# A change to a kernel

A Trainium2 kernel in raw Bass. Each change is traced through the code before it is run; then its result is given, and at the end why.

## The inputs

From the reference program:

~~~python
D_MODEL = 1024
BATCH = 1
SEQ = 1024
DEPTH = 2
DEC_BATCH = 8
DEC_SEQ = 1
PAST_LEN = 4096
PAGE_SIZE = 128
HEAD_DIM = 64
N_A_LAYERS = (DEPTH + 1) // 2
N_C_LAYERS = DEPTH // 2
A_HEADS = 8
A_KV = 2
A_REP = A_HEADS // A_KV
A_Q = A_HEADS * HEAD_DIM
A_KVW = A_KV * HEAD_DIM
A_GATE = 3 * A_HEADS
CMP_LEN = 32
CMP_STRIDE = 16
SEL_BLOCK = 64
SEL_TOPK = 16
WIN_A = 512
NSA_QBLK = 64
FORCE_BONUS = 1000.0
B_WIDTH = D_MODEL // 2
B_GROUP = 16
B_GROUPS = B_WIDTH // B_GROUP
B_STATE = 64
DT_MIN = 1e-3
DT_MAX = 1e-1
IN_A = A_Q + 6 * A_KVW + A_GATE + B_WIDTH
C_HEADS = D_MODEL // HEAD_DIM
C_KV = 2
C_REP = C_HEADS // C_KV
WIN_C = 128
IN_C = (C_HEADS + 2 * C_KV) * HEAD_DIM
NUM_BUCKETS = 32
MAX_DISTANCE = 128
BIAS_HEADS = D_MODEL // HEAD_DIM
D_FF = 2816
CONV_W = 3
EPS = 1e-6
kernel_name = 'hybrid_nsa_s5_swa_convffn_step'
~~~

The reference program's inputs, by name, type and shape:

~~~text
x_prompt: float32 [1, 1024, 1024]
x_sample: float32 [8, 1, 1024]
cache_nsa_cmp: float32 [1, 320, 128, 2, 2, 64]
cache_nsa_sel: float32 [1, 320, 128, 2, 2, 64]
cache_nsa_win: float32 [1, 8, 512, 2, 2, 64]
state_s5_re: float32 [1, 8, 32, 64]
state_s5_im: float32 [1, 8, 32, 64]
cache_swa: float32 [1, 8, 128, 2, 2, 64]
state_ffn_conv: float32 [2, 8, 2, 2816]
page_table: int32 [8, 32]
rel_bias: float32 [32, 16]
norm_mix: float32 [2, 1024]
norm_ffn: float32 [2, 1024]
a_w_in: float32 [1, 1024, 1816]
a_w_out: float32 [1, 1024, 1024]
nsa_q_gain: float32 [1, 64]
nsa_k_gain: float32 [1, 64]
nsa_cmp_pos: float32 [1, 2, 32, 64]
nsa_cmp_w1: float32 [1, 2, 2048, 64]
nsa_cmp_w2: float32 [1, 2, 64, 64]
s5_a_re: float32 [1, 32, 64]
s5_a_im: float32 [1, 32, 64]
s5_log_dt: float32 [1, 32]
s5_b_re: float32 [1, 32, 64, 16]
s5_b_im: float32 [1, 32, 64, 16]
s5_c_re: float32 [1, 32, 16, 64]
s5_c_im: float32 [1, 32, 16, 64]
s5_d: float32 [1, 512]
s5_w_glu: float32 [1, 512, 512]
s5_b_glu: float32 [1, 512]
c_w_in: float32 [1, 1024, 1280]
c_w_out: float32 [1, 1024, 1024]
c_q_gain: float32 [1, 64]
c_k_gain: float32 [1, 64]
c_sinks: float32 [1, 16]
ffn_w_up: float32 [2, 1024, 2816]
ffn_w_gate: float32 [2, 1024, 2816]
ffn_conv_w: float32 [2, 3, 2816]
ffn_conv_b: float32 [2, 2816]
ffn_w_down: float32 [2, 2816, 1024]
~~~

## The kernel

This version passes the check below. Parts that the changes do not touch are left out, as marked.

~~~python
from contextlib import ExitStack
import numpy as np
import concourse.bass as bass
from concourse import mybir
F32 = mybir.dt.float32
F32R = mybir.dt.float32r
U32 = mybir.dt.uint32
I32 = mybir.dt.int32
ALU = mybir.AluOpType
ACT = mybir.ActivationFunctionType
AX = mybir.AxisListType.X
P = 128
D = 1024
KD = D // P
# ... lines 15 to 20 left out
HD = 64
AH, G = 8, 2
CHD = 16
DFF = 2816
KF = DFF // P
# ... lines 26 to 31 left out
GRP, CG, NS = 32, 16, 64
L = 8
NC = T // L
QG = 8
NCK = T // 16 - 1
NCS = PAST // 16 - 1
C_MIX, C_FFN, C_D, C_BGLU, C_CB, C_GAIN, C_POS, C_CW = 0, 16, 32, 36, 40, 84, 88, 120
N_COLA = 120
N_CW = 3 * KF
O_TOEP, O_WIN, O_SWA, O_SEL = 0, 384, 896, 1024
N_OH = 1024 + 129
class Chain:
    def __init__(self, eng, sem):
        self.eng, self.sem, self.n = eng, sem, 0
    def __call__(self, ins):
        self.n += 1
        ins.then_inc(self.sem, 1)
        self.eng.wait_ge(self.sem, self.n)
# ... lines 50 to 53 left out
    def sem(self, name):
        self.n += 1
        self.live.append(self.nc.alloc_semaphore(name=f"{name}_{self.n}"))
        return self.live[-1]
# ... lines 58 to 61 left out
    def sb(self, st, name, shape, dt=F32):
        self.n += 1
        return st.enter_context(self.nc.sbuf_tensor(f"{name}_{self.n}", shape, dt))
def bc(ap, dims):
    return bass.AP(ap.tensor, ap.offset, [list(ap.ap[0])] + [list(d) for d in dims])
def stage_setup(k):
    nc = k.nc
    with ExitStack() as st:
        rows = k.sb(st, "rows", [P, 3, P])
# ... lines 71 to 78 left out
        s_tr, s_trc, s_rep, s_bias, s_biasc = (k.sem(n) for n in (
            "transposed", "transposed_out", "tab_repeated", "bias_made", "bias_out"))
# ... lines 81 to 100 left out
        with nc.Block() as block:
            def copy_job(eng, j):
                src = k.ps[:, j % 4, :]
                copy = eng.tensor_copy if eng is nc.vector else eng.copy
                if j < 2 * KD:
                    copy(k.hT[:, j // 2, (j % 2) * 512:(j % 2) * 512 + 512], src).then_inc(s_trc[j % 2], 1)
                elif j == 2 * KD:
                    copy(k.hT[:, :, T:TA], src[:, 0:KD * NB].rearrange("p (f b) -> p f b", b=NB)).then_inc(s_trc[j % 2], 1)
                elif j == 2 * KD + 1:
                    copy(k.cols[:, 0:N_COLA], src[:, 0:N_COLA]).then_inc(s_trc[j % 2], 1)
                else:
                    c0 = C_CW + (j - 2 * KD - 2) * N_CW
                    copy(k.cols[:, c0:c0 + N_CW], src[:, 0:N_CW]).then_inc(s_trc[j % 2], 1)
            @block.gpsimd
            def _(pool):
                pool.memset(k.ident[:, :], 0.0).then_inc(s_zero, 1)
# ... lines 117 to 203 left out
def stage_norm(k, xs, gain_col, first):
    nc = k.nc
    with ExitStack() as st:
# ... lines 207 to 212 left out
        with nc.Block() as block:
# ... lines 214 to 217 left out
            def _(act):
                def high(j):
                    c, f = spans[j]
                    act.wait_ge(s_xn, j + 1)
                    act.copy(xs.hi[:, f, c * CH:(c + 1) * CH], xn[:, j % 4, :]).then_inc(s_hi, 1)
# ... lines 223 to 266 left out
def stage_split(k, xs, tiles, first):
    nc = k.nc
    s_hi = k.sem("split_high")
    with nc.Block() as block:
# ... lines 271 to 274 left out
        def _(act):
            for m, t in enumerate(tiles):
                act.copy(xs.hi[:, m, :], t).then_inc(s_hi, 1)
# ... lines 278 to 287 left out
class FirstWeights:
    def __init__(self, k, st, sources, kt=KD):
        self.raw = k.sb(st, "w_raw", [P, 2, kt, P])
        self.s_in = [k.sem("weights_in0"), k.sem("weights_in1")]
        self.sources = sources
    def start(self, sp):
        for slot, src in enumerate(self.sources):
            sp.dma_start(self.raw[:, slot, :, :], src).then_inc(self.s_in[slot], 16)
# ... lines 296 to 298 left out
class WeightRing:
    def __init__(self, k, st, first, kt=KD):
        self.raw, self.s_in = first.raw, first.s_in
        self.parts = Split(k, st, "w", [P, 2, kt, P])
        self.s_hi, self.s_lo, self.s_prod = k.sem("weights_high"), k.sem("weights_low"), k.sem("product_ready")
    def load(self, sp, j, slot, turn, src, kt, width=P):
        sp.wait_ge(self.s_lo, j + 1)
        sp.dma_start(self.raw[:, slot, 0:kt, 0:width], src).then_inc(self.s_in[slot], 16)
    def high(self, act, j, slot, turn, kt, width=P):
        act.wait_ge(self.s_in[slot], turn * 16 + 16)
        act.wait_ge(self.s_prod, j * NCH + NCH)
        act.copy(self.parts.hi[:, slot, 0:kt, 0:width], self.raw[:, slot, 0:kt, 0:width]).then_inc(self.s_hi, 1)
# ... lines 311 to 423 left out
def stage_ffn(k, layer, xs, stT, hlast, first):
# ... lines 425 to 433 left out
    with ExitStack() as st:
# ... lines 435 to 441 left out
        def loop(eng, p, body_up, body_down, start=0):
# ... lines 443 to 450 left out
        with nc.Block() as block:
            def rows(w, n, r0=0, nr=D):
# ... lines 453 to 489 left out
            def _(act):
                for p, (f0, nf) in enumerate(parts):
                    j0, turn0 = base[p], base[p] // 2
                    def up(it, next_kt):
                        ring.high(act, it * 2 + (j0 + 1), 1, it + turn0, KD)
                        for c in range(NCH):
# ... lines 496 to 498 left out
                            act.copy(hb[:, 2 + c * CH:2 + (c + 1) * CH], k.ps[:, c, 0:CH]).then_inc(s_h, 1)
# ... lines 500 to 503 left out
                        act.copy(hid.hi[:, bass.ds(it, 1), :], z[:, :].unsqueeze(1)).then_inc(s_hi, 1)
# ... lines 505 to 621 left out
def stage_rows(k, kv, tok, stok, stores, first=None):
# ... lines 623 to 625 left out
    with ExitStack() as st:
        s_tr, s_out, s_store = (k.sem(x) for x in ("rows_transposed", "rows_out", "rows_stored"))
        with nc.Block() as block:
            def take(eng, par):
                for j, (n, h) in enumerate(jobs):
                    if j % 2 != par:
                        continue
                    eng.wait_ge(s_tr, j + 1)
                    src = k.ps[:, j % 8, :]
                    copy = eng.copy if par else eng.tensor_copy
                    if h < 2:
                        copy(tok[:, 4 * h:4 * h + 4, n, :], src.rearrange("p (t f) -> p t f", t=4)).then_inc(s_out[par], 1)
                    else:
                        copy(stok[:, n, :], src[0:NB, 0:P]).then_inc(s_out[par], 1)
# ... lines 640 to 647 left out
            def _(pe):
                for j, (n, h) in enumerate(jobs):
                    if j >= 8:
                        pe.wait_ge(s_out[j % 2], (j - 8) // 2 + 1)
                    if h < 2:
                        for t in range(4):
                            c0 = (4 * h + t) * P
# ... lines 655 to 669 left out
def stage_finish(k):
    nc = k.nc
    jobs = [(t, h) for t in range(TT + 1) for h in range(2)]
    with ExitStack() as st:
        out = k.sb(st, "yrows", [P, 3, D])
        s_tr, s_c0, s_c1, s_y = (k.sem(x) for x in ("y_transposed", "y_out_dve", "y_out_act", "y_stored0"))
        s_y = [s_y, k.sem("y_stored1"), k.sem("y_stored2")]
        with nc.Block() as block:
            def take(eng, par, sem):
                for t in range(TT + 1):
                    j = 2 * t + par
                    eng.wait_ge(s_tr, j + 1)
                    if t >= 3:
                        eng.wait_ge(s_y[t % 3], 16 * (t // 3))
                    n = P if t < TT else NB
                    copy = eng.copy if par else eng.tensor_copy
                    copy(out[0:n, t % 3, par * 512:par * 512 + 512], k.ps[0:n, j % 8, :]).then_inc(sem, 1)
# ... lines 687 to 713 left out
def stage_attend(k, qT, n_heads, branches, oT, gates, space=None):
# ... lines 715 to 735 left out
    with ExitStack() as st:
# ... lines 737 to 747 left out
        s_btab, s_mask0, s_mask, s_sc, s_max, s_exp, s_tr, s_pv, s_o, s_dve, s_sink, s_esink, s_norm = (k.sem(x) for x in (
            "btab_in", "mask_zeroed", "masks_made", "scores_ready", "max_ready", "probs_ready", "probsT_psum",
            "values_done", "heads_out", "dve_step", "sink_ready", "esink_ready", "probs_scaled"))
# ... lines 751 to 753 left out
        def q_tile(i, odd):
            rows = slice(odd * HD, (odd + 1) * HD)
# ... lines 756 to 759 left out
        with nc.Block() as block:
# ... lines 761 to 785 left out
            def _(pe):
                for t in range(n + 5):
                    if t < n:
# ... lines 789 to 795 left out
                        w, c0 = width(t), key_tiles(t)[0] * P
# ... lines 797 to 816 left out
                    if 0 <= t - 4 < n:
# ... lines 818 to 826 left out
                        for x, kti in enumerate(kts):
                            rows = NCK if width(u) == NCK else P
# ... lines 829 to 911 left out
            def _(act):
                def split_queries(i):
# ... lines 914 to 918 left out
                    act.copy(even_dst(0), even).then_inc(s_qh, 1)
                    act.copy(odd_dst(0), odd).then_inc(s_qh, 1)
                    act.copy(qh[HD:P, :, :], odd).then_inc(s_qh, 1)
                split_queries(0)
                for t in range(n + 5):
                    if t < n and t % per_tile == 4 and tasks[t][0] + 1 < TT:
                        split_queries(tasks[t][0] + 1)
                    for gi in steps[t]:
# ... lines 927 to 935 left out
                        act.copy(dst, src).then_inc(s_pt, 1)
# ... lines 937 to 960 left out
def stage_split_keys(k, pairs):
    nc = k.nc
    s_hi = k.sem("keys_high")
    with nc.Block() as block:
        @block.scalar
        def _(act):
            for dst, src in pairs:
                w = src.shape[-1]
                for g in range(G):
                    for half in range(2):
                        act.copy(dst.hi[half * HD:(half + 1) * HD, g, 0:w], src[g * HD:(g + 1) * HD, :]).then_inc(s_hi, 1)
        @block.vector
        def _(dve):
            n = 0
            for dst, src in pairs:
# ... lines 976 to 979 left out
                for g in range(G):
                    rows = slice(g * HD, (g + 1) * HD)
# ... lines 982 to 986 left out
def stage_conv_state(k, layer, stT):
    nc = k.nc
    state, out = k.i["state_ffn_conv"][layer], k.o["ffn_conv_sample"][layer]
    with ExitStack() as st:
        rows = k.sb(st, "state_rows", [2 * NB, DFF])
        s_in, s_pass, s_tr = k.sem("state_in"), k.sem("state_passed"), k.sem("state_transposed")
        with nc.Block() as block:
            @block.sync
            def _(sp):
                sp.dma_start(rows[:, :], state.rearrange("b j f -> (b j) f")).then_inc(s_in, 16)
# ... lines 997 to 999 left out
            def _(pe):
                pe.wait_ge(s_in, 16)
# ... lines 1002 to 1008 left out
def stage_conv_rows(k, layer, hlast):
    nc = k.nc
    with ExitStack() as st:
        rows = k.sb(st, "last_rows", [10, KF, P])
        s_tr, s_out, s_st = k.sem("last_transposed"), k.sem("last_out"), k.sem("last_stored")
        with nc.Block() as block:
# ... lines 1015 to 1028 left out
            def _(sp):
                sp.wait_ge(s_out, -(-KF // 4))
                sp.dma_start(k.o["ffn_conv_prompt"][layer, 0], rows[0:2, :, :].rearrange("r f c -> r (f c)")).then_inc(s_st, 16)
                sp.dma_start(k.o["ffn_conv_sample"][layer, :, 1, :], rows[2:10, :, :].rearrange("r f c -> r (f c)")).then_inc(s_st, 16)
# ... lines 1033 to 1070 left out
def stage_swa_sample(k, qT, stok, oT):
# ... lines 1072 to 1075 left out
    with ExitStack() as st:
        kv = k.sb(st, "swa_rows", [P, NB, 4 * HD])
# ... lines 1078 to 1083 left out
        s_in, s_q0, s_q, s_tr, s_kT, s_sc, s_dve, s_act, s_pTp, s_pT, s_o, s_sink = (k.sem(x) for x in (
            "swa_in", "swa_q_zeroed", "swa_q_ready", "swa_transposed", "swa_kT_ready", "swa_scores", "swa_dve",
            "swa_exp", "swa_pT_psum", "swa_pT_ready", "swa_values", "swa_sink_in"))
        with nc.Block() as block:
            @block.sync
            def _(sp):
                sp.dma_start(kv[0:127, :, :], cache[:, 1:128, :].rearrange("b t c -> t b c")).then_inc(s_in, 16)
                sp.dma_start(kv[127:128, :, :], new[:, 127:128, :].rearrange("b t c -> t b c")).then_inc(s_in, 16)
# ... lines 1092 to 1131 left out
            def _(pe):
                pe.wait_ge(s_in, 32)
# ... lines 1134 to 1143 left out
                pe.transpose(k.ps[:, 3, 0:P], pr[:, :], k.ident[:, :]).then_inc(s_pTp, 1)
                pe.wait_ge(s_pT, 1)
                for b in range(NB):
                    for g in range(G):
                        c0 = b * CHD + g * 8
                        ins = pe.matmul(k.ps[0:HD, 4, c0:c0 + 8], kv[:, b, P + g * HD:P + (g + 1) * HD],
                                        pT[:, c0:c0 + 8], start=True, stop=True)
                ins.then_inc(s_o, 1)
class S5Tensors:
    def __init__(self, k, space):
# ... lines 1154 to 1156 left out
        self.c1, self.c2 = new("c1", GRP * CG), new("c2", GRP * CG)
        self.wb1, self.wb2 = new("wb1", GRP, CG), new("wb2", GRP, CG)
        self.h1, self.h2 = new("h1", 256), new("h2", 256)
        self.pr, self.pi = new("pr", L + 1, GRP), new("pi", L + 1, GRP)
# ... lines 1161 to 1165 left out
class S5Params:
    def __init__(self, k, s, space):
# ... lines 1168 to 1170 left out
        self.ar_rows = ar_rows = carve(2, P, rows=GRP)
        self.c_rows = c_rows = carve(2, 4, P)
        self.h_rows = h_rows = carve(2, 2, P)
        self.b1, self.b2, self.tmp = carve(GRP, CG), carve(GRP, CG), carve(GRP, CG)
        self.names = ("logdt dt ar ai x mag th kk r rc c s m den am1 wr wi t1 t2").split()
        self.v = {n: carve(GRP) for n in self.names}
        self.s_rows, self.s_b, self.s_tr, self.s_dve, self.s_act, self.s_sw0, self.s_sw = (k.sem(x) for x in (
            "s5_rows_in", "s5_b_in", "s5_transposed", "s5_dve", "s5_act", "swap_zeroed", "swap_made"))
# ... lines 1179 to 1181 left out
        for n, name in enumerate(("s5_a_re", "s5_a_im")):
            row_loads += [(ar_rows[:, n, half * NS:(half + 1) * NS], i[name][0]) for half in range(2)]
# ... lines 1184 to 1192 left out
        for dst, src in row_loads:
# ... lines 1194 to 1209 left out
    def tensor(self, pe):
        k, ar_rows, c_rows, h_rows = self.k, self.ar_rows, self.c_rows, self.h_rows
        s_rows, s_tr, row_loads = self.s_rows, self.s_tr, self.row_loads
        pe.wait_ge(s_rows, 16 * len(row_loads))
        for n in range(2):
            pe.transpose(k.ps[:, 0, n * GRP:(n + 1) * GRP], ar_rows[:, n, :], k.ident[0:GRP, 0:GRP])
            for a in range(4):
                pe.transpose(k.ps[:, 1 + n, a * P:(a + 1) * P], c_rows[:, n, a, :], k.ident[:, :])
            for a in range(2):
                ins = pe.transpose(k.ps[:, 3 + n, a * P:(a + 1) * P], h_rows[:, n, a, :], k.ident[:, :])
        ins.then_inc(s_tr, 1)
        pe.wait_ge(self.s_dve, 8)
    def vector(self, dve):
        k, s, v, names, b1, b2, tmp = self.k, self.s, self.v, self.names, self.b1, self.b2, self.tmp
        s_b, s_tr, s_dve, s_act = self.s_b, self.s_tr, self.s_dve, self.s_act
# ... lines 1225 to 1289 left out
        for n in range(1, L):
# ... lines 1291 to 1298 left out
        wr, wi = (bc(v[n][:, :], [[1, GRP], [0, CG]]) for n in ("wr", "wi"))
# ... lines 1300 to 1306 left out
    def scalar(self, act, m):
# ... lines 1308 to 1311 left out
        if m == 4:
            act.wait_ge(s.angles, 1)
            act.activation(v["mag"][:, :], v["x"][:, :], ACT.Exp).then_inc(s_act, 1)
            act.activation(s.mag8[:, :], v["x"][:, :], ACT.Exp, scale=float(L)).then_inc(s_act, 1)
# ... lines 1316 to 1319 left out
def stage_s5_quarter(k, s, qd, u):
    nc = k.nc
    g0 = qd * QG
    NU = NC + NB
    with ExitStack() as st:
        big = lambda name: k.sb(st, name, [P, QG, P])
        ur = k.sb(st, "u_by_step", [P, L, NC])
        U = k.sb(st, "U", [P, QG, NU])
        V, V2, Q, Q2 = big("V"), big("V2"), big("Q"), big("Q2")
        Pm, Pm2, cos, sin = big("Pm"), big("Pm2"), big("cos"), big("sin")
        t1, xr, G = big("t1"), big("xr"), big("G")
        km = k.sb(st, "kernels", [P, P])
        Tm = k.sb(st, "Tm", [P, L, P])
        Tg = k.sb(st, "Tg", [P, QG, P])
        ys = k.sb(st, "y_samples", [CG, QG, NB])
        yb = k.sb(st, "y_samples_back", [P, NB])
        s_Tg = k.sem("T_grouped")
        gcos, gsin, Y, yback = V, V2, xr, ur
        s_ur, s_uw, s_u0, s_u, s_dve, s_tz, s_v, s_q, s_qc, s_km, s_kmc, s_T = (k.sem(x) for x in (
            "u_by_step_ready", "u_written", "u_zeroed", "u_in", "s5q_dve", "T_zeroed", "V_ready", "Q_psum", "Q_ready",
            "kernels_psum", "kernels_ready", "T_in"))
        s_x, s_g, s_y, s_yc, s_yw, s_yb, s_ysp, s_ysc, s_hs = (k.sem(x) for x in (
            "X_ready", "G_ready", "Y_psum", "Y_out", "Y_written", "Y_back", "ys_psum", "ys_ready", "hs_ready"))
        gs = slice(g0, g0 + QG)
        power = lambda t, n, step: bass.AP(t[:, n, g0:g0 + 1].tensor, t[:, n, g0:g0 + 1].offset,
                                           [list(t[:, n, g0:g0 + 1].ap[0]), [1, QG], [step * GRP, L], [0, CG]])
        chan = lambda ap: bc(ap, [[CG, QG], [0, L], [1, CG]])
        wb1, wb2 = chan(s.wb1[:, g0:g0 + 1, 0:1]), chan(s.wb2[:, g0:g0 + 1, 0:1])
        c1, c2 = chan(s.c1[:, g0 * CG:g0 * CG + 1]), chan(s.c2[:, g0 * CG:g0 * CG + 1])
        four = lambda t: t[:, :, :].rearrange("p g (j c) -> p g j c", c=CG)
        with nc.Block() as block:
            @block.scalar
            def _(act):
                act.copy(ur[:, :, :], u[:, 0:T].rearrange("p (n j) -> p j n", j=L)).then_inc(s_ur, 1)
                for b in range(4):
                    act.wait_ge(s_q, b + 1)
                    dst = (Q, Q2)[b // 2][:, 4 * (b % 2):4 * (b % 2) + 4, :]
                    act.copy(dst, k.ps[:, b, :].rearrange("p (g m) -> p g m", g=4)).then_inc(s_qc, 1)
                act.wait_ge(s_km, 1)
                act.copy(km[:, :], k.ps[:, 4, 0:P]).then_inc(s_kmc, 1)
                act.wait_ge(s_T, 16 * 36)
                act.copy(Tg[:, :, :].rearrange("p g (j c) -> p g j c", c=CG),
                         Tm[:, :, :].rearrange("p j (g c) -> p g j c", c=CG)).then_inc(s_Tg, 1)
                for b in range(2):
                    act.wait_ge(s_y, b + 1)
                    act.copy(Y[:, 4 * b:4 * b + 4, :], k.ps[:, 5 + b, :].rearrange("p (g n) -> p g n", g=4)).then_inc(s_yc, 1)
                act.wait_ge(s_ysp, 1)
                act.copy(ys[:, :, :], k.ps[0:CG, 7, 0:QG * NB].rearrange("p (g b) -> p g b", b=NB)).then_inc(s_ysc, 1)
            @block.sync
            def _(sp):
                sp.wait_ge(s_ur, 1)
                sp.dma_start(k.d_u[:, 0:L * NC], ur[:, :, :].rearrange("p j n -> p (j n)")).then_inc(s_uw, 16)
                sp.dma_start(k.d_u[:, L * NC:], u[:, T:TA]).then_inc(s_uw, 16)
                sp.wait_ge(s_uw, 32)
                sp.wait_ge(s_u0, 1)
                steps = k.d_u[:, 0:L * NC].rearrange("(g c) (j n) -> c g j n", c=CG, j=L)
                for j in range(L):
                    sp.dma_start(U[j * CG:(j + 1) * CG, :, 0:NC], steps[:, :, j, :]).then_inc(s_u, 16)
                sp.dma_start(U[(L - 1) * CG:L * CG, :, NC:NU],
                             k.d_u[:, L * NC:].rearrange("(g c) b -> c g b", c=CG)).then_inc(s_u, 16)
                sp.wait_ge(s_kmc, 1)
                sp.wait_ge(s_tz, 1)
                for jp in range(L):
                    for j in range(jp, L):
                        r = (L - 1 - (j - jp)) * CG
                        sp.dma_start(Tm[jp * CG:(jp + 1) * CG, j, :], km[r:r + CG, :]).then_inc(s_T, 16)
                sp.wait_ge(s_yc, 2)
                sp.dma_start(k.d_y, Y[:, :, :].rearrange("p g n -> p (g n)")).then_inc(s_yw, 16)
                sp.wait_ge(s_ysc, 1)
                sp.dma_start(k.d_ys.rearrange("(g c) b -> c g b", c=CG), ys[:, :, :]).then_inc(s_yw, 16)
                sp.wait_ge(s_yw, 32)
                back = k.d_y.rearrange("(j c) (g n) -> c g j n", c=CG, g=QG)
                for g in range(QG):
                    sp.dma_start(yback[g * CG:(g + 1) * CG, :, :], back[:, g, :, :]).then_inc(s_yb, 16)
                sp.dma_start(yb[:, :], k.d_ys).then_inc(s_yb, 16)
                sp.wait_ge(s_yb, 16 * (QG + 1))
                sp.wait_ge(s_T, 16 * 36)
            @block.vector
            def _(dve):
                link = Chain(dve, s_dve)
                dve.memset(U[:, :, NC:NU], 0.0).then_inc(s_u0, 1)
                dve.memset(Tm[:, :, :], 0.0).then_inc(s_tz, 1)
                def combine(out, pa, xa, pb_, xb, op):
                    link(dve.tensor_tensor(four(out), pa, xa, ALU.mult))
                    link(dve.tensor_tensor(four(t1), pb_, xb, ALU.mult))
                    link(dve.tensor_tensor(four(out), four(out), four(t1), op))
                r7, i7 = power(s.pr, L - 1, -1), power(s.pi, L - 1, -1)
                combine(V, r7, wb1, i7, wb2, ALU.add)
                dve.sem_inc(s_v, 1)
                combine(V2, i7, wb1, r7, wb2, ALU.subtract)
                dve.sem_inc(s_v, 1)
# ... lines 1411 to 1460 left out
                up = u[:, 0:T].rearrange("p (n j) -> p n j", j=L)
# ... lines 1462 to 1466 left out
            def _(pe):
                for b in range(4):
                    pe.wait_ge(s_v, b // 2 + 1)
                    for g in range(4):
                        src = (V, V2)[b // 2][:, 4 * (b % 2) + g, :]
                        ins = pe.transpose(k.ps[:, b, g * P:(g + 1) * P], src, k.ident[:, :])
                    ins.then_inc(s_q, 1)
                for g in range(QG):
                    ins = pe.matmul(k.ps[:, 4, g * CG:(g + 1) * CG], V[:, g, :], s.c1[:, (g0 + g) * CG:(g0 + g + 1) * CG],
                                    start=True, stop=True)
                ins.then_inc(s_km, 1)
                pe.wait_ge(s_qc, 4)
                pe.wait_ge(s_kmc, 1)
                pe.wait_ge(s_u, 16 * (L + 1))
                for g in range(QG):
                    pe.matmul(k.ps[:, g // 3, (g % 3) * NU:(g % 3 + 1) * NU], Q[:, g, :], U[:, g, :], start=True, stop=True)
                for g in range(QG):
                    ins = pe.matmul(k.ps[:, 3 + g // 4, (g % 4) * NC:(g % 4 + 1) * NC], Q2[:, g, :], U[:, g, 0:NC],
                                    start=True, stop=True)
                ins.then_inc(s_x, 1)
                pe.wait_ge(s_Tg, 1)
                pe.wait_ge(s_g, 1)
                for g in range(QG):
                    out = k.ps[:, 5 + g // 4, (g % 4) * NC:(g % 4 + 1) * NC]
                    pe.matmul(out, Tg[:, g, :], U[:, g, 0:NC], start=True, stop=False)
                    pe.matmul(out[:, 1:NC], Pm[:, g, :], gcos[:, g, 0:NC - 1], start=False, stop=False)
                    ins = pe.matmul(out[:, 1:NC], Pm2[:, g, :], gsin[:, g, 0:NC - 1], start=False, stop=True)
                    if g % 4 == 3:
                        ins.then_inc(s_y, 1)
                pe.wait_ge(s_hs, 1)
                for g in range(QG):
                    ins = pe.matmul(k.ps[0:CG, 7, g * NB:(g + 1) * NB], s.c1[:, (g0 + g) * CG:(g0 + g + 1) * CG],
                                    s.hnew[:, :, g0 + g], start=True, stop=True)
                ins.then_inc(s_ysp, 1)
def stage_s5_states(k, s):
    nc, o = k.nc, k.o
    with ExitStack() as st:
        fp = k.sb(st, "fin_rows", [GRP, P])
        hs = k.sb(st, "hs_rows", [P, 2, P])
        s_tr, s_c, s_w = k.sem("fin_psum"), k.sem("fin_out"), k.sem("fin_stored")
        with nc.Block() as block:
            @block.tensor
            def _(pe):
                pe.matmul(k.ps[0:GRP, 0, 0:P], s.fin_c[:, :], k.ident[:, :], start=True, stop=False)
                pe.matmul(k.ps[0:GRP, 0, 0:P], s.fin_s[:, :], s.swap[:, :], start=False, stop=True)
                h = s.hnew[:, :, :].rearrange("p b g -> p (b g)")
                pe.transpose(k.ps[:, 1, 0:P], h[:, 0:P], k.ident[:, :])
                pe.transpose(k.ps[:, 1, P:2 * P], h[:, P:2 * P], k.ident[:, :]).then_inc(s_tr, 1)
# ... lines 1515 to 1553 left out
def stage_gates(k, gT, gates):
    nc = k.nc
    with ExitStack() as st:
        gs = k.sb(st, "gates_rows", [NB, 24])
        s_tr, s_c, s_w = k.sem("gates_psum"), k.sem("gates_out"), k.sem("gates_moved")
        with nc.Block() as block:
            @block.tensor
            def _(pe):
                for t in range(TT):
                    pe.transpose(k.ps[:, 0, t * 24:(t + 1) * 24], gT[:, t * P:(t + 1) * P], k.ident[0:24, 0:24])
                pe.transpose(k.ps[0:NB, 0, 192:216], gT[:, T:TA], k.ident[0:24, 0:24]).then_inc(s_tr, 1)
# ... lines 1565 to 1576 left out
class CompressWeights:
    def __init__(self, k, st, w2):
# ... lines 1579 to 1583 left out
        for kv in range(2):
            w1 = i["nsa_cmp_w1"][0, kv]
            for r in range(2):
                half = w1[r * 1024:(r + 1) * 1024, :]
                loads.append((w1s[:, kv, :, r * HD:(r + 1) * HD], half.rearrange("(a p) h -> p a h", p=P)))
                for g in range(2):
                    loads.append((w1p[g * HD:(g + 1) * HD, kv, :, r * HD:(r + 1) * HD],
                                  half.rearrange("(s d) h -> d s h", d=HD)))
            loads.append((w2[:, kv, :], i["nsa_cmp_w2"][0, kv]))
    def start(self, sp):
        for dst, src in self.loads:
            sp.dma_start(dst, src).then_inc(self.s_w, 16)
def stage_compress_prompt(k, cw, w2, posb, kvT, kc, vc):
    nc, i = k.nc, k.i
    with ExitStack() as st:
# ... lines 1599 to 1603 left out
        with nc.Block() as block:
# ... lines 1605 to 1608 left out
            def _(pe):
                pe.wait_ge(s_w, 16 * len(loads))
                for kv in range(2):
                    for r in range(2):
                        for a in range(8):
                            c = C_POS + kv * 16 + r * 8 + a
                            ins = pe.matmul(k.ps[0:HD, 7, kv:kv + 1], w1s[:, kv, a, r * HD:(r + 1) * HD],
                                            k.cols[:, c:c + 1], start=(r == 0 and a == 0), stop=(r == 1 and a == 7))
                for x in range(4):
                    kv, g = x // 2, x % 2
                    gr = slice(g * HD, (g + 1) * HD)
                    for s in range(16):
                        ins = pe.matmul(k.ps[:, x, 0:64], w1p[gr, kv, s, :], kvT[gr, kv, s:T:16],
                                        start=(s == 0), stop=(s == 15))
                    ins.then_inc(s_u, 1)
                for x in range(4):
                    kv, g = x // 2, x % 2
                    pe.wait_ge(s_g, x + 1)
                    if kv == 0:
# ... lines 1628 to 1634 left out
            def _(act):
                for x in range(4):
                    act.wait_ge(s_u, x + 1)
                    act.copy(t1[:, x, 0:NCK], k.ps[HD:P, x, 1:64]).then_inc(s_t, 1)
# ... lines 1639 to 1680 left out
def stage_window_sample(k, qb, oacc, move):
# ... lines 1682 to 1684 left out
    with ExitStack() as st:
        kv = k.sb(st, "win_rows", [P, NB, 4, 4 * HD])
# ... lines 1687 to 1690 left out
        s_in = [k.sem(f"win_in{b}") for b in range(NB)]
        s_moved = k.sem("moved")
        s_tr, s_kT, s_qk, s_dve, s_p, s_pTp, s_pT, s_o = (k.sem(x) for x in (
            "win_tr", "win_kT_ready", "win_qk", "win_dve", "win_probs", "win_pT_psum", "win_pT_ready", "win_o"))
        with nc.Block() as block:
            @block.sync
            def _(sp):
                for b in range(NB):
                    sp.dma_start(kv[0:127, b, :, :].rearrange("p j c -> p (j c)"),
                                 cache[b, 1:509, :].rearrange("(p j) c -> p (j c)", j=4)).then_inc(s_in[b], 16)
                    sp.dma_start(kv[127:128, b, 0:3, :], cache[b:b + 1, 509:512, :]).then_inc(s_in[b], 16)
                    sp.dma_start(kv[127:128, b, 3, :], new[b:b + 1, 511, :]).then_inc(s_in[b], 16)
# ... lines 1703 to 1705 left out
            def _(pe):
                for b in range(NB + 1):
                    if b < NB:
                        if b >= 2:
                            pe.wait_ge(s_kT, b - 1)
                        pe.wait_ge(s_in[b], 48)
                        for j in range(4):
                            ins = pe.transpose(k.ps[:, b % 2, j * P:(j + 1) * P], kv[:, b, j, 0:P], k.ident[:, :])
# ... lines 1714 to 1719 left out
                for j in range(4):
                    ins = pe.transpose(k.ps[:, 3, j * 64:(j + 1) * 64], sc[:, j * P:(j + 1) * P], k.ident[0:64, 0:64])
                ins.then_inc(s_pTp, 1)
                pe.wait_ge(s_pT, 1)
                for b in range(NB):
                    for g in range(G):
                        c0 = b * AH + g * 4
                        for j in range(4):
                            ins = pe.matmul(k.ps[0:HD, 4, c0:c0 + 4], kv[:, b, j, P + g * HD:P + (g + 1) * HD],
                                            pT[:, j, c0:c0 + 4], start=(j == 0), stop=(j == 3))
# ... lines 1730 to 1750 left out
def stage_index(k, idx):
    nc, i = k.nc, k.i
    with ExitStack() as st:
# ... lines 1754 to 1757 left out
        s_in, s_c, s_t, s_tc, s_x, s_one = (k.sem(x) for x in (
            "pages_in", "pages_float", "pages_tr", "pagesT_ready", "idx_psum", "pagesT_ones"))
        with nc.Block() as block:
            @block.sync
            def _(sp):
                sp.dma_start(pti[:, :], i["page_table"]).then_inc(s_in, 16)
                sp.dma_start(ex[:, :, :], i["index_onehot"][0:NPAGE + 1, 0:2 * P].rearrange("a (h p) -> a h p", h=2)).then_inc(s_in, 16)
            @block.vector
            def _(dve):
                dve.memset(ptT[:, :], 1.0).then_inc(s_one, 1)
                dve.wait_ge(s_in, 32)
# ... lines 1769 to 1775 left out
            def _(pe):
                pe.wait_ge(s_c, 1)
                pe.transpose(k.ps[0:NPAGE, 0, 0:NB], pt[:, :], k.ident[0:NB, 0:NB]).then_inc(s_t, 1)
                pe.wait_ge(s_tc, 1)
                for h in range(2):
                    ins = pe.matmul(k.ps[:, 1, h * NB:(h + 1) * NB], ex[:, h, :], ptT[:, :], start=True, stop=True)
                ins.then_inc(s_x, 1)
def stage_compress_sample(k, idx, w2, posb, kc, vc):
    nc = k.nc
    table = k.i["cache_nsa_cmp"][0].rearrange("n (c s) k g d -> (n c) (s k g d)", s=16)
    units = [(b, h) for b in range(NB) for h in range(2)]
    with ExitStack() as st:
        w1s = k.sb(st, "w1s", [P, 2, 8, P])
        X = k.sb(st, "chunks", [P, 3, 16 * 4 * HD])
        R = k.sb(st, "grouped", [P, 2, 2, 16 * HD])
        xT = k.sb(st, "chunksT", [P, 4, 4, P])
        hid = k.sb(st, "hids", [HD, 2, 4, 256])
        t1 = k.sb(st, "half1s", [HD, 2, 256])
        s_in = [k.sem(f"chunks_in{n}") for n in range(3)]
        s_r = [k.sem("keys_grouped"), k.sem("values_grouped")]
        s_tr, s_u, s_z, s_t, s_hid, s_g, s_w2, s_kv = (k.sem(x) for x in (
            "chunksT_psum", "us_psum", "hids_zeroed", "half1s_out", "hids_summed", "hids_ready", "w2_done", "kv_out"))
        s_xT = [k.sem("chunksT_act"), k.sem("chunksT_dve")]
        s_w1 = k.sem("w1s_in")
        with nc.Block() as block:
            @block.sync
            def _(sp):
                for kv in range(2):
                    for r in range(2):
                        sp.dma_start(w1s[:, kv, :, r * HD:(r + 1) * HD],
                                     k.i["nsa_cmp_w1"][0, kv, r * 1024:(r + 1) * 1024, :].rearrange(
                                         "(a p) h -> p a h", p=P)).then_inc(s_w1, 16)
            @block.gpsimd
            def _(pool):
                for u, (b, h) in enumerate(units):
                    if u >= 3:
                        pool.wait_ge(s_r[0], u - 2)
                        pool.wait_ge(s_r[1], u - 2)
                    pool.indirect_dma_start(X[:, u % 3, :], None, table,
                                            bass.IndirectOffsetOnAxis(ap=idx[:, h, b:b + 1], axis=0)).then_inc(s_in[u % 3], 16)
            def regroup(eng, kv, u):
                eng.wait_ge(s_in[u % 3], 16 * (u // 3 + 1))
                if u >= 1:
                    eng.wait_ge(s_tr, 8 * (u - 1) + 4 * kv + 4)
                src = X[:, u % 3, :].rearrange("p (s k g d) -> p k g s d", k=2, g=2, d=HD)[:, kv]
                copy = eng.tensor_copy if kv else eng.copy
                copy(R[:, kv, :, :].rearrange("p g (s d) -> p g s d", d=HD), src).then_inc(s_r[kv], 1)
            def copy_out(eng, par, u):
                for q in range(8 * u + par, 8 * u + 8, 2):
                    eng.wait_ge(s_tr, q + 1)
                    if q >= 4:
                        eng.wait_ge(s_u, q - 3)
                    copy = eng.tensor_copy if par else eng.copy
                    copy(xT[:, q % 4, :, :], k.ps[:, q % 2, :].rearrange("p (a n) -> p a n", a=4)).then_inc(s_xT[par], 1)
            @block.tensor
            def _(pe):
                pe.wait_ge(s_w1, 16 * 4)
                def products(q):
                    u, x, half = q // 8, (q % 8) // 2, q % 2
                    b, h = units[u]
                    if h == 0 and half == 0 and b >= 1:
                        pe.wait_ge(s_hid, 4 * (b - 1) + x + 1)
                    pe.wait_ge(s_xT[q % 2], q // 2 + 1)
                    for a in range(4):
                        ins = pe.matmul(k.ps[:, 2 + x, h * P:(h + 1) * P], w1s[:, x // 2, 4 * half + a, :],
                                        xT[:, q % 4, a, :], start=(half == 0 and a == 0), stop=(half == 1 and a == 3))
                    ins.then_inc(s_u, 1)
                def second(b):
                    if b >= 1:
                        pe.wait_ge(s_kv, 2 * b)
                    for x in range(4):
                        kv, g = x // 2, x % 2
                        pe.wait_ge(s_g, 4 * b + x + 1)
                        if kv == 0:
                            ins = pe.matmul(k.ps[g * HD:(g + 1) * HD, 6, 0:256], w2[:, 0, :], hid[:, b % 2, x, :],
                                            start=True, stop=True)
                        else:
                            for h in range(2):
                                c0 = h * P + g * HD
                                ins = pe.matmul(k.ps[:, 7, c0:c0 + HD], hid[:, b % 2, x, h * P:(h + 1) * P], w2[:, 1, :],
                                                start=True, stop=True)
                        ins.then_inc(s_w2, 1)
                for q in range(8 * len(units) + 1):
                    if q < 8 * len(units):
                        u, x, half = q // 8, (q % 8) // 2, q % 2
                        pe.wait_ge(s_r[x // 2], u + 1)
                        if q >= 2:
                            pe.wait_ge(s_xT[q % 2], (q - 2) // 2 + 1)
                        for a in range(4):
                            c0 = (4 * half + a) * P
                            ins = pe.transpose(k.ps[:, q % 2, a * P:(a + 1) * P], R[:, x // 2, x % 2, c0:c0 + P], k.ident[:, :])
                        ins.then_inc(s_tr, 1)
                    if q >= 1:
                        products(q - 1)
                    if q % 16 == 8 and q >= 24:
                        second(q // 16 - 1)
                second(NB - 1)
            def hidden(eng, b, part):
                for x in range(4):
                    if part == "act":
                        eng.wait_ge(s_u, 16 * b + 8 + 2 * x + 2)
                        if 4 * b + x >= 2:
                            eng.wait_ge(s_hid, 4 * b + x - 1)
                        eng.copy(t1[:, x % 2, 0:255], k.ps[HD:P, 2 + x, 1:256]).then_inc(s_t, 1)
                    elif part == "dve":
                        eng.wait_ge(s_t, 4 * b + x + 1)
                        if b >= 2:
                            eng.wait_ge(s_w2, 4 * (b - 2) + x + 1)
                        eng.tensor_tensor(hid[:, b % 2, x, 0:255], k.ps[0:HD, 2 + x, 0:255], t1[:, x % 2, 0:255],
                                          ALU.add).then_inc(s_hid, 1)
                    else:
                        eng.wait_ge(s_hid, 4 * b + x + 1)
                        eng.activation(hid[:, b % 2, x, :], hid[:, b % 2, x, :], ACT.Gelu_apprx_tanh,
                                       bias=posb[:, x // 2:x // 2 + 1]).then_inc(s_g, 1)
            @block.scalar
            def _(act):
                act.wait_ge(s_z, 1)
                regroup(act, 0, 0)
                for u, (b, h) in enumerate(units):
                    copy_out(act, 0, u)
                    if u + 1 < len(units):
                        regroup(act, 0, u + 1)
                    if h == 1:
                        hidden(act, b, "act")
                        hidden(act, b, "gelu")
            @block.vector
            def _(dve):
                dve.memset(hid[:, :, :, 255:256], 0.0).then_inc(s_z, 1)
                dve.wait_ge(s_z, 1)
                def rows_out(b):
                    dve.wait_ge(s_w2, 4 * b + 4)
                    dve.tensor_copy(kc[:, b, :], k.ps[:, 6, 0:256]).then_inc(s_kv, 1)
                    dve.tensor_copy(vc[:, :, b, :], k.ps[:, 7, 0:256].rearrange("p (h c) -> p h c", h=2)).then_inc(s_kv, 1)
                regroup(dve, 1, 0)
                for u, (b, h) in enumerate(units):
                    if h == 1 and b >= 1:
                        rows_out(b - 1)
                    copy_out(dve, 1, u)
                    if u + 1 < len(units):
                        regroup(dve, 1, u + 1)
                    if h == 1:
                        hidden(dve, b, "dve")
                rows_out(NB - 1)
def stage_cmp_sample(k, qb, kc, vc, oacc, imp):
    nc = k.nc
    with ExitStack() as st:
        sc = k.sb(st, "cmp_scores", [64, 256])
        pr = k.sb(st, "cmp_probs", [64, 256])
        pT = k.sb(st, "cmp_pT", [P, 2, 2, 64])
# ... lines 1925 to 1928 left out
        s_in, s_qk, s_dve, s_p, s_pTp, s_pT, s_o, s_ip, s_ic, s_im = (k.sem(x) for x in (
            "cover_in", "cmp_qk", "cmp_dve", "cmp_p", "cmp_pT_psum", "cmp_pT_ready", "cmp_o", "imp_psum", "imp_part_ready",
            "imp_sum"))
        with nc.Block() as block:
            @block.sync
            def _(sp):
                sp.dma_start(cover[:, :, :], k.i["index_onehot"][:, 384:512].rearrange("p (h s) -> p h s", h=2)).then_inc(s_in, 16)
                sp.dma_start(gsum[:, :], k.i["index_onehot"][0:64, 512:576]).then_inc(s_in, 16)
            @block.tensor
            def _(pe):
# ... lines 1939 to 1941 left out
                for n, src in enumerate((sc, pr)):
                    pe.wait_ge(s_p, n + 1)
                    for h in range(2):
                        ins = pe.transpose(k.ps[:, 1, (2 * n + h) * 64:(2 * n + h + 1) * 64], src[:, h * P:(h + 1) * P],
                                           k.ident[0:64, 0:64])
                ins.then_inc(s_pTp, 1)
                pe.wait_ge(s_pT, 1)
                pe.wait_ge(s_in, 32)
# ... lines 1950 to 1954 left out
                for b in range(NB):
                    for g in range(G):
                        c0 = b * AH + g * 4
                        for h in range(2):
                            ins = pe.matmul(k.ps[0:HD, 4, c0:c0 + 4], vc[:, h, b, g * HD:(g + 1) * HD],
                                            pT[:, 1, h, c0:c0 + 4], start=(h == 0), stop=(h == 1))
# ... lines 1961 to 1983 left out
def stage_select(k, imp, sidx, bias):
    nc, i = k.nc, k.i
    with ExitStack() as st:
# ... lines 1987 to 1999 left out
        tmp = k.sb(st, "bias_tmp", [64, L, 16, 8])
        bT = k.sb(st, "baseT", [17, 64])
        ex = k.sb(st, "expand2", [17, P])
        s_in, s_io, s_dve, s_b, s_t, s_tc, s_x = (k.sem(x) for x in (
            "ptb_in", "iota_made", "sel_dve", "base_ready", "baseT_psum", "baseT_ready", "sidx_psum"))
        with nc.Block() as block:
            @block.sync
            def _(sp):
                for b in range(NB):
                    sp.dma_start(pti[b * AH:(b + 1) * AH, :], i["page_table"][b:b + 1, :].broadcast_to([AH, NPAGE])).then_inc(s_in, 16)
                sp.dma_start(ex[:, :], i["index_onehot"][0:17, 256:384]).then_inc(s_in, 16)
# ... lines 2011 to 2014 left out
            def _(dve):
# ... lines 2016 to 2026 left out
                dve.wait_ge(s_in, 16 * (NB + 1))
# ... lines 2028 to 2039 left out
                for n in range(2):
                    near = bc(k.b_sel[:, n * 64:n * 64 + 1], [[8, L], [0, 16], [1, 8]])
                    which = bc(e[:, n, 0:1], [[0, L], [1, 16], [0, 8]])
# ... lines 2043 to 2051 left out
            def _(pe):
                pe.wait_ge(s_b, 1)
                pe.transpose(k.ps[0:16, 0, 0:64], base[:, :], k.ident[0:64, 0:64]).then_inc(s_t, 1)
                pe.wait_ge(s_tc, 1)
                pe.matmul(k.ps[:, 1, 0:16], ex[:, :], bT[:, 0:64:4], start=True, stop=True).then_inc(s_x, 1)
def stage_sel_sample(k, qb, sidx, bias, oacc):
# ... lines 2058 to 2060 left out
    NX = 3
    n_u = 2 * NB
    with ExitStack() as st:
        X = k.sb(st, "sel_rows", [P, NX, 8, 4 * HD])
# ... lines 2065 to 2069 left out
        s_in = [k.sem(f"sel_in{n}") for n in range(NX)]
        s_new = [k.sem(f"sel_new{n}") for n in range(NX)]
        s_z, s_tr, s_kT, s_v, s_qk, s_dve, s_p, s_pTp, s_pT, s_o = (k.sem(x) for x in (
            "sel_zeroed", "sel_tr", "sel_kT_ready", "sel_v_ready", "sel_qk", "sel_dve", "sel_probs", "sel_pT_psum",
            "sel_pT_ready", "sel_o"))
        with nc.Block() as block:
            @block.gpsimd
            def _(pool):
                pool.wait_ge(s_z, 1)
                for u in range(n_u):
# ... lines 2080 to 2082 left out
                    pool.indirect_dma_start(X[0:120, u % NX, :, :].rearrange("p j c -> p (j c)"), None, table,
                                            bass.IndirectOffsetOnAxis(ap=sidx[0:120, u:u + 1], axis=0)).then_inc(s_in[u % NX], 16)
            @block.sync
            def _(sp):
                sp.wait_ge(s_z, 1)
                for u in range(n_u):
# ... lines 2089 to 2091 left out
                    sp.dma_start(X[120:121, u % NX, 0, :], new[u // 2:u // 2 + 1, :]).then_inc(s_new[u % NX], 16)
            @block.tensor
            def _(pe):
# ... lines 2095 to 2100 left out
                for u in range(n_u):
                    pe.wait_ge(s_in[u % NX], 16 * (u // NX + 1))
# ... lines 2103 to 2124 left out
            def _(act):
                for u in range(n_u):
                    act.wait_ge(s_in[u % NX], 16 * (u // NX + 1))
                    act.wait_ge(s_new[u % NX], 16 * (u // NX + 1))
                    act.copy(V[:, u, :, :], X[:, u % NX, :, P + (u % 2) * HD:P + (u % 2 + 1) * HD]).then_inc(s_v, 1)
                sm.exp(act, sc[:, :], sc[:, :])
            @block.vector
            def _(dve):
                link = Chain(dve, s_dve)
                dve.memset(X[96:P, :, :, :], 0.0).then_inc(s_z, 1)
# ... lines 2135 to 2269 left out
        k.ident = k.sb(ctx, "ident", [P, P])
# ... lines 2271 to 2280 left out
        k.ps = ctx.enter_context(nc.psum_tensor("ps", [P, 8, 512], F32))
# ... lines 2282 to 2328 left out
    for half in range(2):
# ... lines 2330 to 2333 left out
    for half in range(2):
# ... lines 2335 to 2357 left out
    arrays, ins = {}, {}
# ... lines 2359 to 2362 left out
        ins[name] = nc.dram_tensor(f"in_{name}_dram", a.shape, mybir.dt.from_np(a.dtype), kind="ExternalInput").ap()
# ... lines 2364 to 2367 left out
~~~

## The check

Each version is built for the chip and then run in the instruction-level simulator with its race detector on. The run must end, and the outputs must be finite and agree with the reference within bounds. A version can fail by a data race, a semaphore race, a deadlock, NaN or inf, wrong values, a read of memory that it has not written, or a refusal by the build. The simulator fills memory that was never written with NaN and refuses most reads of bytes that still belong to an earlier tile.

## Change 1, to the kernel above

~~~diff
--- before.py
+++ after.py
@@ -1787,12 +1787,10 @@
     with ExitStack() as st:
         w1s = k.sb(st, "w1s", [P, 2, 8, P])
         X = k.sb(st, "chunks", [P, 3, 16 * 4 * HD])
-        R = k.sb(st, "grouped", [P, 2, 2, 16 * HD])
         xT = k.sb(st, "chunksT", [P, 4, 4, P])
         hid = k.sb(st, "hids", [HD, 2, 4, 256])
         t1 = k.sb(st, "half1s", [HD, 2, 256])
         s_in = [k.sem(f"chunks_in{n}") for n in range(3)]
-        s_r = [k.sem("keys_grouped"), k.sem("values_grouped")]
         s_tr, s_u, s_z, s_t, s_hid, s_g, s_w2, s_kv = (k.sem(x) for x in (
             "chunksT_psum", "us_psum", "hids_zeroed", "half1s_out", "hids_summed", "hids_ready", "w2_done", "kv_out"))
         s_xT = [k.sem("chunksT_act"), k.sem("chunksT_dve")]
@@ -1809,17 +1807,9 @@
             def _(pool):
                 for u, (b, h) in enumerate(units):
                     if u >= 3:
-                        pool.wait_ge(s_r[0], u - 2)
-                        pool.wait_ge(s_r[1], u - 2)
+                        pool.wait_ge(s_tr, 8 * (u - 2))
                     pool.indirect_dma_start(X[:, u % 3, :], None, table,
                                             bass.IndirectOffsetOnAxis(ap=idx[:, h, b:b + 1], axis=0)).then_inc(s_in[u % 3], 16)
-            def regroup(eng, kv, u):
-                eng.wait_ge(s_in[u % 3], 16 * (u // 3 + 1))
-                if u >= 1:
-                    eng.wait_ge(s_tr, 8 * (u - 1) + 4 * kv + 4)
-                src = X[:, u % 3, :].rearrange("p (s k g d) -> p k g s d", k=2, g=2, d=HD)[:, kv]
-                copy = eng.tensor_copy if kv else eng.copy
-                copy(R[:, kv, :, :].rearrange("p g (s d) -> p g s d", d=HD), src).then_inc(s_r[kv], 1)
             def copy_out(eng, par, u):
                 for q in range(8 * u + par, 8 * u + 8, 2):
                     eng.wait_ge(s_tr, q + 1)
@@ -1858,12 +1848,14 @@
                 for q in range(8 * len(units) + 1):
                     if q < 8 * len(units):
                         u, x, half = q // 8, (q % 8) // 2, q % 2
-                        pe.wait_ge(s_r[x // 2], u + 1)
+                        if q % 8 == 0:
+                            pe.wait_ge(s_in[u % 3], 16 * (u // 3 + 1))
+                        rows = X[:, u % 3, :].rearrange("p (s k g d) -> p k g s d", k=2, g=2, d=HD)[:, x // 2, x % 2]
                         if q >= 2:
                             pe.wait_ge(s_xT[q % 2], (q - 2) // 2 + 1)
                         for a in range(4):
-                            c0 = (4 * half + a) * P
-                            ins = pe.transpose(k.ps[:, q % 2, a * P:(a + 1) * P], R[:, x // 2, x % 2, c0:c0 + P], k.ident[:, :])
+                            s0 = 2 * (4 * half + a)
+                            ins = pe.transpose(k.ps[:, q % 2, a * P:(a + 1) * P], rows[:, s0:s0 + 2, :], k.ident[:, :])
                         ins.then_inc(s_tr, 1)
                     if q >= 1:
                         products(q - 1)
@@ -1890,11 +1882,8 @@
             @block.scalar
             def _(act):
                 act.wait_ge(s_z, 1)
-                regroup(act, 0, 0)
                 for u, (b, h) in enumerate(units):
                     copy_out(act, 0, u)
-                    if u + 1 < len(units):
-                        regroup(act, 0, u + 1)
                     if h == 1:
                         hidden(act, b, "act")
                         hidden(act, b, "gelu")
@@ -1906,13 +1895,10 @@
                     dve.wait_ge(s_w2, 4 * b + 4)
                     dve.tensor_copy(kc[:, b, :], k.ps[:, 6, 0:256]).then_inc(s_kv, 1)
                     dve.tensor_copy(vc[:, :, b, :], k.ps[:, 7, 0:256].rearrange("p (h c) -> p h c", h=2)).then_inc(s_kv, 1)
-                regroup(dve, 1, 0)
                 for u, (b, h) in enumerate(units):
                     if h == 1 and b >= 1:
                         rows_out(b - 1)
                     copy_out(dve, 1, u)
-                    if u + 1 < len(units):
-                        regroup(dve, 1, u + 1)
                     if h == 1:
                         hidden(dve, b, "dve")
                 rows_out(NB - 1)
~~~

### Trace

1. The diff, hunk by hunk, all inside `stage_compress_sample`.
   - Hunk 1 deletes the SBUF tensor `R` (`[P, 2, 2, 1024]` fp32, 16 KiB per partition) and the two semaphores `s_r`.
   - Hunk 2 changes the gpsimd guard on the three slots of `X` from `s_r[0]`, `s_r[1]` at `u - 2` to `s_tr` at `8 * (u - 2)`, and deletes `regroup` with its waits on `s_in` and `s_tr`.
   - Hunk 3 changes the tensor queue: the wait on `s_r` becomes a wait on `s_in[u % 3]` when `q % 8 == 0`. The transpose source becomes `rows[:, s0:s0 + 2, :]`, a view of `X`; it still writes PSUM bank `q % 2`.
   - Hunks 4 and 5 remove the `regroup` calls from the scalar and vector queues.

2. Names. Is anything deleted still used? `R` appeared in `regroup` and in the transpose; `s_r` in `regroup`, the pool guard and the tensor wait. All are gone or replaced. The new local `rows` lives in the tensor function; `products` and `second` never use that name, and both assign their own `x`. No stale reference remains.

3. Does the new view select the same numbers? `X` holds per partition `(s k g d)` with s=16, k=2, g=2, d=64, so s steps 256 elements, k 128, g 64. The old `R[:, kv, g, s*64+d]` equals `X[s, kv, g, d]`. The old slice began at `c0 = (4*half + a)*128`, which is s = 2*(4*half + a), with 128 elements covering two s values.
   - q=0, a=0: s0=0, s 0 and 1, k=0, g=0: old columns 0..127.
   - q=5 (x=2, half=1), a=1: s0=10, k=1, g=0: old columns 640..767 of `R[:,1,0]`.
   - q=127 (u=15, x=3, half=1), a=3: s0=14, s 14 and 15, k=1, g=1: the last legal pair.
   The order is s-major then d, the order `xT` had before. Values agree.

4. Is the operand legal? The view is `[128, 2, 64]` with steps 256 and 1 inside a partition. The largest offset is 15*256 + 128 + 64 + 63 = 4095, inside the slot's 4096 elements. Partitions come only from dim 0, as the Trainium skill's SBUF page requires, and that page describes operands with several step/count pairs. The start is fp32 aligned. It has 128 elements, matching the output's 128 partitions, and the contraction is 128 partitions against `k.ident[:, :]`, whose free size matches the 128 output columns. No printed transpose in this kernel takes a source with two free dims that cannot merge, so whether the builder insists on a two-dimensional shape is not visible. No printed line or known hardware rule forbids it. This stays an uncertainty rather than a finding.

5. Is `X` landed before the read? PE waits at q=0 for `s_in[0] >= 16`, q=8 for `s_in[1] >= 16`, q=16 for `s_in[2] >= 16`, q=24 for `s_in[0] >= 32`, and q=120 (u=15) for `s_in[0] >= 96`. Slot 0 receives u=0,3,6,9,12,15, six DMAs, 96 in total. The wait precedes the unit's first transpose, and q%8 = 1..7 follow it on the same queue. Each full count of 16 means all data has landed.

6. Could two DMAs in flight share one slot semaphore? DMA u=3 waits for `s_tr >= 8`. That eighth increment comes from q=7, behind PE's wait for `s_in[0] >= 16`. So DMA 0 is complete and its wait consumed before DMA 3 is issued. For u=9 the guard is 56, the end of unit 6, slot 0; for u=15 it is 104, the end of unit 12, slot 0. The increments cannot be confused.

7. Can a gather overwrite `X` while PE still reads it? `s_tr` is incremented by the fourth transpose of each q. The TensorE page states that matmuls start and complete in program order, so the increment covers all four. The value 8*(u-2) means units 0 to u-3 are transposed, and u-3 is the last user of slot u%3. PE is now the sole reader of `X`. This write-after-read is closed by `pool.wait_ge(s_tr, 8 * (u - 2))`.

8. Waits lost with `regroup`: ACT and DVE no longer wait on `s_in`, nor on `s_tr >= 8*(u-1)+4*kv+4`. Did either protect something besides `R` and `X`?
   - PSUM 0/1: PE reuses bank q%2 after `s_xT[q % 2] >= (q-2)//2+1`. At q=2 that is `s_xT[0] >= 1`, the copy of q=0; at q=127 it is `s_xT[1] >= 63`, the copy of q=125. The reader waits for `s_tr >= q+1`.
   - `xT` slot q%4: the copy waits for `s_u >= q-3`; at q=4 this is 1, products(0) done.
   - `t1` slot x%2: `s_hid >= 4*b + x - 1`; for b=0, x=2 that is 1, the sum of x=0.
   - `hid`: DVE for b=2 waits for `s_w2 >= x+1`, the products of b=0. ACT's gelu follows `s_hid`, including its write of column 255. The memset of that column is covered by `act.wait_ge(s_z, 1)`, still present.
   None of these depended on the removed waits.

9. Banks 2..5. Products for h=0 of b=1 start at q=16 and wait for `s_hid >= 1`, so ACT's read and DVE's read of bank 2 are over, since `s_hid` follows `s_t`. PE's h=1 matmuls in b=0 follow completed h=0 groups, so a second `start` loses no open sum. ACT reads bank 2+x after `s_u >= 16*b+8+2*x+2`; for b=0, x=0 that is 10, products(9), the end of h=1 for x=0. DVE reads the same bank only after `s_t`.

10. Deadlock by hand. PE needs DMA 0, which is unguarded. After q=7, copies for q=6 and 7 need `s_u >= 3` and 4, met by products(2) and products(3). At the middle, ACT finishes `copy_out(1)` and enters hidden(0), needing `s_u` up to 16. PE issues q=16 after `s_xT[0] >= 8` (q=14 copied) and `s_in[2]`, whose DMA is unguarded, then products(15) raises `s_u` to 16. DVE reaches hidden(0) after its `copy_out(1)`. ACT x=2 gets `s_hid >= 1` from DVE, and gelu gets 4. Then ACT copies q=16 and products(16) continues.

11. At q=24 PE needs `s_in[0] >= 32`; DMA 3 required only `s_tr >= 8`. It then runs products(23) and second(0), with `s_g` 1..4 already made by ACT. DVE at u=3 runs `rows_out(0)` waiting for `s_w2 >= 4`, which second(0) gives without needing q=25. second(1) at q=40 waits for `s_kv >= 2`, made before DVE's `copy_out(3)`. At the end q=128 runs products(127), hidden(7) follows, second(7) waits for `s_kv >= 14` from `rows_out(6)`, and `rows_out(7)` finishes. No cycle appears.

12. Remaining points. The unwritten-memory question for `X`: each gather fills 128 partitions by 4096 elements, the table's row width (16*256), before any transpose of that slot. Every gather is consumed by a PE wait, so none is outstanding at the block's end. SBUF use falls by 16 KiB. PE reads fp32 from `X` as it did from `R`.

13. Weighing. No race, hang or altered value follows from the printed lines. The riskiest new access is PE's direct read of `X[:, u % 3]` against the next gather, closed by `pool.wait_ge(s_tr, 8 * (u - 2))` together with the `s_in` wait. The residual risk is a builder shape check on the `[128, 2, 64]` transpose source. The forecast is a pass.

Verdict before the run: it passes the check (chance of passing: 83 in 100).

### Result

The version was refused by the build.

~~~text
AssertionError: matmul: the stationary operand (lhsT) lowers to [[12288, 128], [256, 2], [1, 64]], which must be a [K, M] pattern with exactly one free dimension (got 3 dims including the partition dim); slice or rearrange lhsT so its free dims merge (the compiler back end: "RHS AP can only have one free dimension")
  line 2280, in build: layer_a(k)
  line 2234, in layer_a: stage_compress_sample(k, idx, w2, posb, kc, vc)
  line 1820, in stage_compress_sample: @block.tensor
  line 1858, in _: ins = pe.transpose(k.ps[:, q % 2, a * P:(a + 1) * P], rows[:, s0:s0 + 2, :], k.ident[:, :])
~~~

## Trying a fix

Step 4 left the operand's shape open; the build settles it. The stationary operand of `pe.transpose` lowers to [[12288, 128], [256, 2], [1, 64]]. 12288 is the partition row of `X`, 3 slots of 4096. In `(s k g d)` order, one `s` step is 2*2*64 = 256 elements but only 64 are taken, so the two free dims cannot merge. The deleted `R` had packed them. The change's `rows[:, s0:s0 + 2, :]` set this off. A repair must give each transpose one contiguous run while `xT` keeps s-major order. Taking one `s` per transpose does this: 64 columns land in PSUM partitions 0 to 63, the next 64 in 64 to 127. Restoring `R` would undo the change. No other printed transpose has this view.

~~~diff
--- before.py
+++ after.py
@@ -1855,6 +1855,7 @@
                             pe.wait_ge(s_xT[q % 2], (q - 2) // 2 + 1)
                         for a in range(4):
-                            s0 = 2 * (4 * half + a)
-                            ins = pe.transpose(k.ps[:, q % 2, a * P:(a + 1) * P], rows[:, s0:s0 + 2, :], k.ident[:, :])
+                            for e in range(2):
+                                ins = pe.transpose(k.ps[e * HD:(e + 1) * HD, q % 2, a * P:(a + 1) * P],
+                                                   rows[:, 2 * (4 * half + a) + e, :], k.ident[:, :])
                         ins.then_inc(s_tr, 1)
                     if q >= 1:
~~~

Each source is now [128, 64] with unit step, one free dim, and each output is [64, 128]. The pair fills all 128 partitions in the old order. `s_tr` still rises once per `q`, after the eighth transpose, so every wait count holds. The new risk is a transpose written at PSUM partition 64; `second` already writes a matmul there, which supports it. A pass is likely unless an access hidden by the refusal shows a race. Chance of passing: 87 in 100.

The patched version was refused by the build.

~~~text
DOES NOT COMPILE: (Matmult: I-11760)Source Kernel "kernel:"File "kernel.py",line 1858 [INTERNAL_ERROR] [NCC_IBIR151] PSUM partition on transpose matrix multiplication outputs must be 0, got partition 64 instead!
[cut]
~~~

### A second try, on top of the first

The first fault is gone: the one-free-dim refusal no longer shows, but the patch fell short by bringing in a second refusal. The compiler asks that the PSUM partition of a transpose output be 0 and got 64; the message is cut after its first stack lines. With `e` = 1, the slice `e * HD:(e + 1) * HD` starts at 64. The evidence in `second` covered an ordinary matmul, whose output `g * HD:(g + 1) * HD` starts at 64, not a transpose. Both halves are still needed to fill 128 partitions. A repair has to place the upper half without transpose mode: `pe.matmul` with the 64 columns stationary and `k.ident` moving computes lhsT.T @ identity, the same values, as `stage_s5_states` does with `s.fin_c`.

~~~diff
--- before.py
+++ after.py
@@ -1856,6 +1856,6 @@
                         for a in range(4):
                             for e in range(2):
-                                ins = pe.transpose(k.ps[e * HD:(e + 1) * HD, q % 2, a * P:(a + 1) * P],
-                                                   rows[:, 2 * (4 * half + a) + e, :], k.ident[:, :])
+                                ins = pe.matmul(k.ps[e * HD:(e + 1) * HD, q % 2, a * P:(a + 1) * P],
+                                                rows[:, 2 * (4 * half + a) + e, :], k.ident[:, :], start=True, stop=True)
                         ins.then_inc(s_tr, 1)
                     if q >= 1:
~~~

The transpose-output rule no longer applies, and an ordinary matmul at PSUM partition 64 already builds in `second`. Each product writes [64, 128] from a [128, 64] stationary and a [128, 128] identity. Every one starts and stops its own group, so cleared bits lose no partial sum, and `s_tr` keeps its counts. The risk left is fp32 rounding through the multiplier, which should be within bounds, or a race first exposed once the build succeeds. A pass is expected. Chance of passing: 90 in 100.

The patched version passed the check.

The pass confirms that one `s` per product gives a legal stationary operand and an accepted output at partition 64, with the change's waits kept; the patched version was not run on a chip. It cures the fault for the check. It gives up four transposes per `q` for eight matmuls, the `e` = 0 half too, though only `e` = 1 was refused. "A repair must give each transpose one contiguous run" is too strict: the message asks for one free dimension. "A repair has to place the upper half without transpose mode" is too strict as well: a copy out of PSUM can move rows between partitions, as the copy of `k.ps[HD:P, 2 + x, 1:256]` into `t1` does, though the banks and copies would then have to be laid out anew.

## Why change 1 failed

One build rule refused the change, and a second refused the first try. The first is on the stationary operand: its free dimensions have to merge into one. The Trainium skill's TensorE page makes a transpose a matmul, `out = in.T @ identity`, so the data operand is the stationary one. The second showed in the first try: a transpose has to write from PSUM partition 0, while an ordinary matmul may start at 64, as `second` does.

Before the change, `regroup` copied into `R` in `p g (s d)` order, so that one transpose could take a run of 128 columns and fill all output partitions from 0. That protected these lines from both rules.

On a chip. The build refuses this version, so no program exists and nothing reaches a chip.

The trace in hindsight. Step 4 reached the right place and closed it wrongly. It noted a source with "two free dims that cannot merge", then wrote "No printed line or known hardware rule forbids it" and kept only a residual risk. It cited the SBUF page on step/count pairs, which speaks of operands in general, and took this to cover the operand that is loaded as weights. It never named the transpose source as lhsT.

The printed code gave a hint: the passing kernel spent two copies per unit in `regroup` only to bring s and d together, and its transposes took `c0:c0 + P` slices. Likewise `Tg` exists so that `Tg[:, g, :]` is one run as a matmul's first operand. For the second rule, every printed transpose writes from PSUM partition 0, while the output at `g * HD` in `second` is an ordinary matmul's. These suggest the limits without proving them.

The counts in steps 3 and 5 to 11 hold on recount. The patched version keeps the change's waits and its one `s_tr` increment per `q`, and its pass is in line with them. The trace named no second fault.

To carry over. When a change feeds a transpose or a matmul's lhsT straight from a rearranged view, write out its lowered step/count pairs and confirm that all free dimensions merge into one; here 256 against 64 did not. When splitting the transpose to mend that, check each output's start partition: a matmul accepted at 64 does not show that a transpose is.
